# A change to a kernel

A Trainium2 kernel in Tile. Each change is traced through the code before it is run; then its result is given, and at the end why.

## The inputs

From the reference program:

~~~python
D_MODEL = 1024
BATCH = 1
SEQ = 512
DEPTH = 4
DEC_BATCH = 8
DEC_SEQ = 1
PAST_LEN = 512
PAGE_SIZE = 128
N_MIXERS = 3
N_A = (DEPTH + 2) // 3
N_B = (DEPTH + 1) // 3
N_C = DEPTH // 3
NSA_HEADS = 16
NSA_KV_HEADS = 4
NSA_GROUP = NSA_HEADS // NSA_KV_HEADS
HEAD_DIM = D_MODEL // NSA_HEADS
Q_WIDTH = NSA_HEADS * HEAD_DIM
KV_WIDTH = NSA_KV_HEADS * HEAD_DIM
NSA_IN = Q_WIDTH + 6 * KV_WIDTH + 3 * NSA_HEADS
CMP_LEN = 32
CMP_STRIDE = 16
SLC_BLOCK = 64
TOP_N = 16
WINDOW = 512
Q_BLOCK = 128
FORCE_BONUS = 1e3
ATTN_SCALE = HEAD_DIM ** -0.5
NEG_INF = -1e30
GMLP_WIDTH = D_MODEL
GMLP_GROUPS = 8
GMLP_GROUP_DIM = GMLP_WIDTH // GMLP_GROUPS
GMLP_CHUNK = 128
HGRN_EXPAND = 128
HGRN_HEADS = D_MODEL // HGRN_EXPAND
HGRN_DK = HGRN_EXPAND
HGRN_DV = D_MODEL // HGRN_HEADS
HGRN_WIDTH = HGRN_HEADS * HGRN_DK
HGRN_CHUNK = 64
FFN_HIDDEN = ((8 * D_MODEL + 3 * 256 - 1) // (3 * 256)) * 256
DEEPNORM_ALPHA = (2 * DEPTH) ** 0.25
DEEPNORM_BETA = (8 * DEPTH) ** -0.25
~~~

The reference program's inputs, by name, type and shape:

~~~text
x_prompt: float32 [1, 512, 1024]
x_sample: float32 [8, 1, 1024]
cache_cmp_kv: float32 [2, 40, 128, 2, 4, 64]
cache_slc_kv: float32 [2, 40, 128, 2, 4, 64]
cache_win_kv: float32 [2, 8, 512, 2, 4, 64]
state_hgrn: float32 [1, 8, 8, 128, 128]
page_table: int32 [8, 4]
ln_gain: float32 [4, 2, 1024]
ln_bias: float32 [4, 2, 1024]
ffn_w_in: float32 [4, 1024, 5632]
ffn_w_out: float32 [4, 2816, 1024]
nsa_w_in: float32 [2, 1024, 2608]
nsa_b_gate: float32 [2, 48]
nsa_w_cmp: float32 [2, 2, 32, 64, 64]
nsa_pe_cmp: float32 [2, 2, 32, 64]
nsa_w_out: float32 [2, 1024, 1024]
gmlp_w_in: float32 [1, 1024, 2048]
gmlp_b_in: float32 [1, 2048]
gmlp_ln_v: float32 [1, 2, 1024]
gmlp_w_sp: float32 [1, 8, 128, 128]
gmlp_b_sp: float32 [1, 8, 128]
gmlp_w_out: float32 [1, 1024, 1024]
hgrn_w_in: float32 [1, 1024, 4096]
hgrn_lb_logits: float32 [4, 1024]
hgrn_norm_gain: float32 [1, 128]
hgrn_w_out: float32 [1, 1024, 1024]
~~~

## The kernel

This version passes the check below. Parts that the changes do not touch are left out, as marked.

~~~python
from contextlib import ExitStack
import concourse.bass as bass
import concourse.tile as tile
from concourse import mybir
from concourse._compat import with_exitstack
FT = mybir.dt.float32
FR = mybir.dt.float32r
I32 = mybir.dt.int32
AF = mybir.ActivationFunctionType
OP = mybir.AluOpType
AX = mybir.AxisListType
DEPTH = 4
TP, TS = 512, 8
T = TP + TS
HS = ((0, 256), (256, 520))
ALPHA = (2 * DEPTH) ** 0.25
EPS = 1e-5
CH = (8, 7, 7)
NFF = sum(CH)
SLOTS = 38
LAG = 3
PVLAG = 2
DEFER = 0
AHEAD = 3
LN_EXP, SIGMOID, GELU, SILU = 6, 2, 10, 18
def chain(*gs):
    for g in gs:
        yield from g
def alternate(*gs):
    live = list(gs)
    while live:
        for x in list(live):
            try:
                next(x)
                yield
            except StopIteration:
                live.remove(x)
def wait(n):
    for _ in range(n):
        yield
def step(g, n):
    for _ in range(n):
        next(g, None)
def run(g):
    for _ in g:
        pass
class Weights:
    def __init__(self, net):
        self.net, self.nc = net, net.nc
        self.src, self.raw, self.hl = [], {}, {}
        self.nd = self.ncv = 0
        self.rawn, self.ahead = 3, 2
    def plan(self, aps):
        i0 = len(self.src)
        self.src += aps
        return list(range(i0, len(self.src)))
    def _dma(self):
        ap = self.src[self.nd]
        t = self.net.flat(FT)
        self.nc.sync.dma_start(t[:, :ap.shape[1]], ap)
        self.raw[self.nd] = t
        self.nd += 1
    def _conv(self):
        i = self.ncv
        while self.nd <= i:
            self._dma()
        n = self.src[i].shape[1]
        r = self.raw.pop(i)
        h, l = self.net.flat(FR), self.net.flat(FR)
        c = (n // 256) * 128
        for a, b in ((0, c), (c, n)):
            self.nc.scalar.copy(h[:, a:b], r[:, a:b])
            self.nc.vector.tensor_sub(l[:, a:b], r[:, a:b], h[:, a:b].bitcast(FT))
        self.hl[i] = (h, l)
        self.ncv += 1
    def need(self, i):
        lim = min(len(self.src), i + 1 + self.ahead)
        while self.ncv < lim:
            self._conv()
        while self.nd < min(len(self.src), self.ncv + self.rawn):
            self._dma()
        return self.hl[i]
    def done(self, i):
        del self.hl[i]
class Split:
    def __init__(self, net):
        self.net, self.h, self.l = net, {}, {}
        self.pend = {}
    def pair(self, j):
        if j not in self.h:
            self.h[j], self.l[j] = self.net.slot(FR), self.net.slot(FR)
        return self.h[j], self.l[j]
    def put(self, k, c0, c1, src):
        h, l = self.pair(k // 2)
        self.net.split(h[:, k % 2, c0:c1], l[:, k % 2, c0:c1], src)
    def put2(self, j, c0, c1, src):
        h, l = self.pair(j)
        self.net.split(h[:, :, c0:c1], l[:, :, c0:c1], src)
    def get(self, k, c0, c1):
        if c0 in self.pend:
            run(self.pend.pop(c0))
        return self.h[k // 2][:, k % 2, c0:c1], self.l[k // 2][:, k % 2, c0:c1]
class Net:
    def __init__(self, ctx, tc, a):
        self.tc, self.nc, self.a = tc, tc.nc, a
        self.cp = ctx.enter_context(tc.tile_pool(name="cp", bufs=1))
        self.gp = ctx.enter_context(tc.tile_pool(name="gp", bufs=SLOTS))
        self.sm = ctx.enter_context(tc.tile_pool(name="sm", bufs=2))
        self.pp = ctx.enter_context(tc.tile_pool(name="pp", bufs=8, space=bass.MemoryType.PSUM))
        self.W = Weights(self)
        self.x = self.cp.tile([128, 8, T], FT, name="x")
        self.X = Split(self)
        self.par = []
        self.tab = None
    def ps(self):
        return self.pp.tile([128, 512], FT, name="ps", tag="ps")
    def slot(self, dt=FT):
        return self.gp.tile([128, 2, 528], dt, name="g", tag="g")
    def flat(self, dt=FT):
        return self.slot(dt).rearrange("p a b -> p (a b)")
    def small(self, name, n, bufs=1, dt=FT):
        return self.sm.tile([128, n], dt, name=name, tag=name, bufs=bufs)
    def row(self):
        return self.sm.tile([128, 264], FT, name="row", tag="row", bufs=8)
    def setup(self):
        nc, a = self.nc, self.a
        for h in range(2):
            c0, c1 = HS[h]
            nc.scalar.dma_start(self.x[:, :, c0:c1], a["xT"][:, :, c0:c1])
        self.ones = self.cp.tile([128, 128], FT, name="ones")
        nc.gpsimd.memset(self.ones, 1.0 / 1024)
        self.ones8 = self.cp.tile([128, 128], FT, name="ones8")
        nc.gpsimd.memset(self.ones8, 1.0 / 128)
        self.eps = self.cp.tile([128, 1], FT, name="eps")
        nc.gpsimd.memset(self.eps, EPS)
        self.ident = self.cp.tile([128, 128], FT, name="ident")
        nc.scalar.dma_start(self.ident, a["ident"])
        gb = self.cp.tile([128, 9, 2, 8], FT, name="lngb")
        nc.scalar.dma_start(gb, a["ln_gb"])
        self.gb = gb
        self.gn = self.cp.tile([128, 9, 8], FT, name="lngn")
        nc.gpsimd.tensor_scalar(self.gn, gb[:, :, 0, :], -0.5, None, op0=OP.mult)
        for h in range(2):
            c0, c1 = HS[h]
            for j in range(4):
                self.X.put2(j, c0, c1, self.x[:, 2 * j:2 * j + 2, c0:c1])
    def split(self, h, l, src):
        self.nc.scalar.copy(h, src)
        self.nc.vector.tensor_sub(l, src, h.bitcast(FT))
    def spawn(self, g, rate=1.0):
        self.par.append([g, rate, 0.0])
        return g
    def tick(self):
        for x in list(self.par):
            x[2] += x[1]
            while x[2] >= 1:
                x[2] -= 1
                try:
                    next(x[0])
                except StopIteration:
                    self.par.remove(x)
                    break
    def drain(self):
        while self.par:
            self.tick()
    def mm(self, unit, nk, R, half):
        nc = self.nc
        H, L = self.W.need(unit)
        c0, c1 = HS[half]
        n = c1 - c0
        p = self.ps()
        for k in range(nk):
            s = slice(k * 128, k * 128 + 128)
            a, b = R.get(k, c0, c1)
            nc.tensor.matmul(p[:, :n], H[:, s], a, start=k == 0, stop=False)
            nc.tensor.matmul(p[:, :n], L[:, s], a, start=False, stop=False)
            nc.tensor.matmul(p[:, :n], H[:, s], b, start=False, stop=k == nk - 1)
            if k % 2:
                self.tick()
        return p
    @staticmethod
    def order(n, first, last):
        o = [(i, 0) for i in range(first)] + [(i, 1) for i in range(first)]
        for i in range(first, n - last):
            o += [(i, 0), (i, 1)]
        return o + [(i, 0) for i in range(n - last, n)] + [(i, 1) for i in range(n - last, n)]
    def ln(self, half, li, sums, pair, out):
        nc = self.nc
        c0, c1 = HS[half]
        n = c1 - c0
        yield
        pm = self.ps()
        nc.tensor.matmul(pm[:, :n], self.ones, sums[:, :n], start=True, stop=True)
        yield
        q, sq = [], []
        for j in range(4):
            xs = pair(j, c0, c1)
            if j % 2 == 0:
                sq.append(self.flat()[:, :4 * n].rearrange("p (b t) -> p b t", b=4))
            nc.vector.tensor_sub(xs, xs, pm[:, None, :n].to_broadcast([128, 2, n]))
            nc.scalar.activation(sq[-1][:, 2 * (j % 2):2 * (j % 2) + 2], xs, AF.Square)
            if j % 2:
                yield
        for j in range(2):
            q.append(self.row())
            nc.vector.tensor_reduce(q[-1][:, :n], sq[j].rearrange("p b t -> p t b"), op=OP.add, axis=AX.X)
            yield
        yield
        pv = self.ps()
        for i in range(2):
            nc.tensor.matmul(pv[:, :n], self.ones, q[i][:, :n], start=i == 0, stop=i == 1)
        y = self.row()[:, :n]
        yield
        self.guess([y], [pv[:, :n]])
        yield
        self.newton([y], [pv[:, :n]])
        for j in range(4):
            xs = pair(j, c0, c1)
            nc.vector.tensor_mul(xs, xs, y[:, None, :].to_broadcast([128, 2, n]))
            for k in (0, 1):
                kk = 2 * j + k
                nc.gpsimd.tensor_scalar(xs[:, k], xs[:, k], self.gn[:, li, kk:kk + 1],
                                        self.gb[:, li, 1, kk:kk + 1], op0=OP.mult, op1=OP.add)
# ... lines 224 to 226 left out
    def table(self, i):
        nc = self.nc
        if self.tab != i:
            self.tab = i
            nc.scalar.add_instruction(mybir.InstLoadActFuncSet(
                act_func_set_id=i, name=nc.get_next_instruction_name(), engine=mybir.EngineType.Activation))
    def guess(self, ys, vs):
        self.table(LN_EXP)
        for y, v in zip(ys, vs):
            self.nc.scalar.activation(y, v, AF.Ln, bias=self.eps[:, 0:1])
        for y in ys:
            self.nc.scalar.activation(y, y, AF.Exp, scale=-0.5)
    def newton(self, ys, vs):
        nc = self.nc
        ws = [self.row()[:, :y.shape[1]] for y in ys]
        for w, y, v in zip(ws, ys, vs):
            nc.vector.scalar_tensor_tensor(w, v, EPS, y, op0=OP.add, op1=OP.mult)
        for w, y in zip(ws, ys):
            nc.vector.tensor_mul(w, w, y)
        for w, y in zip(ws, ys):
            nc.vector.scalar_tensor_tensor(y, w, -3.0, y, op0=OP.add, op1=OP.mult)
    def xpair(self, j, c0, c1):
        return self.x[:, 2 * j:2 * j + 2, c0:c1]
    def add_sum(self, sums, m, blk, prev, n):
        s = sums[:, :n]
        if m == 1:
            self.nc.gpsimd.tensor_add(s, prev, blk)
        elif m > 1:
            (self.nc.vector if m == 7 else self.nc.gpsimd).tensor_add(s, s, blk)
    def out_proj(self, units, nk, R, scale, li, first=0, last=4, final=False):
        nc = self.nc
        X = Split(self)
# ... lines 259 to 278 left out
    def plan_ffn(self, layer):
        a = self.a
        u, j0 = [], 0
        for n in CH:
            u.append(self.W.plan([a["ffn_in"][layer, j, s].rearrange("p k c -> p (k c)")
                                  for j in range(j0, j0 + n) for s in range(2)]))
            u.append(self.W.plan([a["ffn_out"][layer, m, :, j0:j0 + n].rearrange("p k c -> p (k c)")
                                  for m in range(8)]))
            j0 += n
        return u
    def ffn(self, layer, u):
        nc = self.nc
        X = self.X
# ... lines 292 to 307 left out
    def plan_gmlp(self, layer):
        a = self.a
        f = lambda ap: ap.rearrange("p k c -> p (k c)")
        self.gm = {}
        return (self.W.plan([f(a["gmlp_in"][m]) for m in list(range(8, 16)) + list(range(8))]),
                self.W.plan([f(a["gmlp_out"][m]) for m in range(8)]))
    def gmlp(self, layer, plan):
        nc, a = self.nc, self.a
        u_in, u_out = plan
        X = self.X
# ... lines 318 to 327 left out
        V = [self.slot() for _ in range(4)]
        U = [self.slot() for _ in range(4)]
        O = Split(self)
        sums = [self.row() for h in range(2)]
        def vout(j, c0, c1, xs):
            if c1 == T:
                nc.sync.dma_start(a["gv"][:, 2 * j:2 * j + 2, :], xs[:, :, TP - c0:T - c0])
# ... lines 335 to 390 left out
    def plan_hgrn(self, layer):
        a = self.a
        f = lambda ap: ap.rearrange("p k c -> p (k c)")
        return (self.W.plan([f(a["hgrn_in"][8 * b + h]) for h in range(8) for b in (1, 3, 0, 2)]),
                self.W.plan([f(a["hgrn_out"][m]) for m in range(8)]))
    def hgrn(self, layer, plan):
        nc, a = self.nc, self.a
        u_in, u_out = plan
        X = self.X
# ... lines 400 to 422 left out
        m8 = self.sm.tile([8, 8], FT, name="m8", tag="m8", bufs=1)
# ... lines 424 to 431 left out
        O = Split(self)
        c4 = lambda ap: ap.rearrange("p (c t) -> p c t", c=4)
        sl = lambda c: slice(c * 128, c * 128 + 128)
        def sample(h, QK, FV, G, S0):
            yield from wait(4)
            pt = self.ps()
            nc.tensor.transpose(pt[:8, :128], QK[:, 1, 512:520], self.ident)
# ... lines 439 to 443 left out
            nc.vector.tensor_mul(vd[:8], m8[:, :, None].to_broadcast([8, 8, 128]),
                                 pt[:8, None, 128:256].to_broadcast([8, 8, 128]))
            yield from wait(3)
            for i in range(2):
                pp = self.ps()
# ... lines 449 to 458 left out
        def head(h, QK, FV, G, smp):
            f, v, sg, o = FV[:, 0], FV[:, 1], G[:, 0], G[:, 1]
            at = c4(attn[:, h % 2, :512])
            ZB = self.slot()
# ... lines 463 to 473 left out
                def halves(t, o0, s0):
                    ap = t[:, 0]
                    return bass.AP(tensor=ap.tensor, offset=ap.offset + o0,
                                   ap=[ap.ap[0], [s0, 2], [2 * w, n], [1, w]])
# ... lines 478 to 485 left out
            def level(i):
                p = P[i] = self.ps()
                qk = cur[i]
                for c in range(4):
                    nc.tensor.matmul(p[:, sl(c)], qk[:, 1, sl(c)], qk[:, 0, sl(c)], start=True, stop=True)
            def put(i):
                nc.vector.copy_predicated(at, mask[:, None, i, :].to_broadcast([128, 4, 128]), c4(P.pop(i)))
# ... lines 493 to 511 left out
            VK = self.slot()
            vt, kt = VK[:, 0], VK[:, 1]
            nc.scalar.copy(vt[:, :512], pv)
            nc.scalar.copy(kt[:, :512], pk)
            yield from wait(2)
            pz = self.ps()
            for c in range(4):
                nc.tensor.matmul(pz[:, sl(c)], kt[:, sl(c)], vt[:, sl(c)], start=True, stop=True)
            yield
            Z = c4(ZB[:, 0, :512])
# ... lines 522 to 525 left out
            nc.sync.dma_start(a["hp"][h], Z[:, 3])
            yield from wait(3)
            po = self.ps()
            for c in range(4):
# ... lines 530 to 536 left out
            for c0, c1 in HS:
                nc.scalar.activation(rows[c0][:, :c1 - c0], o[:, c0:c1], AF.Square)
            yield from wait(2)
            pm = {c0: self.ps() for c0, c1 in HS}
            for c0, c1 in HS:
# ... lines 542 to 557 left out
        for h in range(8):
            S0 = self.flat()[:, :1024].rearrange("p (b v) -> p b v", b=8)
            nc.gpsimd.dma_start(S0, a["hgrn_state"][:, h].rearrange("b k v -> k b v"))
            QK, FV, G = self.slot(), self.slot(), self.slot()
# ... lines 562 to 564 left out
                p = self.mm(u_in[4 * h + m], 8, X, hf)[:, :n]
                if m == 0:
                    f, k = FV[:, 0, c0:c1], QK[:, 1, c0:c1]
                    self.table(SIGMOID)
                    nc.scalar.activation(f, p, AF.Sigmoid)
                    nc.scalar.activation(k, p, AF.Sigmoid, scale=-1.0)
                    nc.vector.tensor_scalar(f, f, oml[:, h:h + 1], lb[:, h:h + 1], op0=OP.mult, op1=OP.add)
                    nc.vector.tensor_scalar(k, k, oml[:, h:h + 1], None, op0=OP.mult)
                elif m == 1:
                    self.table(SIGMOID)
                    nc.scalar.activation(G[:, 0, c0:c1], p, AF.Sigmoid)
                    nc.vector.tensor_mul(G[:, 0, c0:c1], G[:, 0, c0:c1], p)
                elif m == 2:
                    nc.scalar.copy(QK[:, 0, c0:c1], p)
                else:
                    nc.scalar.copy(FV[:, 1, c0:c1], p)
            if gen is not None:
                run(gen)
            smp = self.spawn(sample(h, QK, FV, G, S0))
            gen = self.spawn(head(h, QK, FV, G, smp))
        run(gen)
        self.out_proj(u_out, 8, O, ALPHA, 2 * layer)
    def plan_nsa(self, layer):
        a, j = self.a, layer // 3
        f = lambda ap: ap.rearrange("p k c -> p (k c)")
        return (self.W.plan([f(a["nsa_in"][j, m]) for m in range(21)]),
                self.W.plan([f(a["nsa_out"][j, m]) for m in range(8)]))
    def nsa(self, layer, plan):
        nc, a = self.nc, self.a
        u_in, u_out = plan
        lj = layer // 3
        X = self.X
        nphys = a["cache_cmp"].shape[1]
        self.W.rawn, self.W.ahead = 2, 1
        cst = self.small("ncst", 672)
        nc.scalar.dma_start(cst, a["nsa_cst"])
        tri = cst[:, :512]
        cmask = cst[:, 512:640].rearrange("p (q c) -> p q c", q=4)
        valid = cst[:, 640:641]
        m8, gm = cst[:, 641:649], cst[:, 649:653]
        brsel, hsel = cst[:48, 653:656], cst[:48, 656:672]
        ptt = self.sm.tile([1, 32], I32, name="ptt", tag="ptt", bufs=1)
        nc.scalar.dma_start(ptt, a["page_table"].rearrange("a b -> (a b)")[None, :])
        bgate = self.small("nbg", 1)
        nc.scalar.dma_start(bgate, a["nsa_bg"][lj])
        WC = [self.flat()[:, :1024].rearrange("p (l c) -> p l c", l=8) for _ in range(2)]
        for kv in range(2):
            nc.scalar.dma_start(WC[kv], a["nsa_wc"][lj, :, kv])
        kcS = self.sm.tile([128, 2, 2, 9, 32], FT, name="kcS", tag="kcS", bufs=1)
        nc.gpsimd.memset(kcS, 0.0)
        zero = self.flat()
        nc.gpsimd.memset(zero, 0.0)
        KV, PTC = self.flat(FR), self.slot(FR)
        nc.vector.tensor_copy(KV, zero)
        nc.vector.tensor_copy(PTC.rearrange("p a b -> p (a b)"), zero)
        KC = KV[:, :768].rearrange("p (g s c) -> p g s c", g=2, s=2)
        VC = KV[:, 768:1024].rearrange("p (g c) -> p g c", g=2)
        KN = self.sm.tile([128, 2, 2, 2, 8], FT, name="KN", tag="KN", bufs=1)
        Qd = self.sm.tile([128, 2, 8, 16], FT, name="Qd", tag="Qd", bufs=1)
        nc.gpsimd.memset(Qd, 0.0)
        gt = self.sm.tile([128, 4, 48], FT, name="gt", tag="gt", bufs=1)
        g3 = self.small("g3", 4)
        oT = [None] * 4
        c4 = lambda ap: ap.rearrange("p (c t) -> p c t", c=4)
        Q, K, V, F = {}, {}, {}, {}
        SG = self.slot()
        sg = SG[:, 0]
        def page(i, dst, src):
            v = nc.sync.value_load(ptt[0:1, i:i + 1], min_val=0, max_val=nphys - 1)
            nc.sync.dma_start(dst, src[bass.DynSlice(v, 1)])
        def gates():
            p = self.ps()
            for b in range(4):
                nc.tensor.transpose(p[:, b * 128:b * 128 + 128], sg[:, b * 128:b * 128 + 128], self.ident)
            M = SG[:48, 1, :128].rearrange("p (b h) -> p b h", b=8)
            nc.vector.tensor_mul(M, sg[:48, 512:520, None].to_broadcast([48, 8, 16]),
                                 hsel[:, None, :].to_broadcast([48, 8, 16]))
            yield
            p2 = self.ps()
            nc.tensor.matmul(p2[:, :3], M.rearrange("p b h -> p (b h)"), brsel, start=True, stop=True)
            nc.vector.tensor_copy(gt, c4(p)[:, :, :48])
            nc.vector.tensor_copy(g3[:, :3], p2[:, :3])
            yield
        def compress(g):
            src = a["cache_cmp"][lj].rearrange("n p g c -> n g p c")[:, g]
            A = self.flat()[:64, :592].rearrange("p (v n) -> p v n", v=2)
            B = self.flat()[:64, :592].rearrange("p (v n) -> p v n", v=2)
            for c0, c1 in ((0, 18), (18, 37)):
                cm = self.sm.tile([128, 19, 128], FT, name="cm", tag="cm", bufs=1)
                for i in range(c0, min(c1, 32)):
                    page(i, cm[:, i - c0, :], src)
                    if i % 4 == 3:
                        yield
                cv = cm.rearrange("p n (v l j) -> p n v l j", v=2, l=8)
                if c1 == 37:
                    nc.sync.dma_start(cm[:, 18, :], a["nsa_pe"][lj])
                    while (g, 0) not in F:
                        yield
                    kf = F.pop((g, 0))
                    for kv in range(2):
                        sv = kf[kv * 64:kv * 64 + 64, 0, :512].rearrange("p (n j l m) -> p n l j m", n=4, j=8, l=8)
                        for m in range(2):
                            for n in range(4):
                                eng = nc.scalar.copy if m else nc.vector.tensor_copy
                                eng(cv[m * 64:m * 64 + 64, 14 + n, kv], sv[:, n, :, :, m])
                        yield
                n = (c1 - c0) * 8
                for kv in range(2):
                    p = self.ps()
                    for l in range(8):
                        nc.tensor.matmul(p[:, :n], WC[kv][:, l], cv[:, :c1 - c0, kv, l, :], start=l == 0, stop=l == 7)
                    nc.scalar.copy(A[:, kv, c0 * 8:c1 * 8], p[:64, :n])
                    nc.scalar.copy(B[:, kv, c0 * 8:c1 * 8], p[64:, :n])
                    yield
            r = g % 2 * 64
            pet = self.small("pet", 2)[:64]
            w = lambda ap: ap.rearrange("p (b c) -> p b c", c=32)[:, :, :31]
            for kv in range(2):
                nc.vector.tensor_add(pet[:, kv:kv + 1], A[:, kv, 288:289], B[:, kv, 289:290])
                nc.vector.scalar_tensor_tensor(kcS[r:r + 64, kv, g // 2, :, :31], w(A[:, kv, :288]), pet[:, kv:kv + 1],
                                               w(B[:, kv, 1:289]), op0=OP.add, op1=OP.add)
            yield
            kc = kcS[r:r + 64, 0, g // 2, 8, :31]
            H, L = KC[:, g % 2, 0, :31], KC[:, g % 2, 1, :31]
            o = 64 - r
            nc.scalar.copy(H[r:r + 64], kc)
            nc.scalar.copy(H[o:o + 64], kc)
            nc.vector.tensor_sub(L[r:r + 64], kc, H[r:r + 64].bitcast(FT))
            nc.vector.tensor_sub(L[o:o + 64], kc, H[r:r + 64].bitcast(FT))
            p = self.ps()
            nc.tensor.transpose(p[:32, :128], kcS[:, 1, g // 2, 8, :], self.ident)
            vc = VC[:32, g % 2]
            nc.scalar.copy(vc[:, :64], p[:32, r:r + 64])
            nc.vector.tensor_sub(vc[:, 64:], p[:32, r:r + 64], vc[:, :64].bitcast(FT))
            yield
        def values(g):
            V[g] = self.slot(FR)
            for br in (1, 2):
                p = self.ps()
                kf = F.pop((g, br))
                for b in range(4):
                    nc.tensor.transpose(p[:, b * 128:b * 128 + 128], kf[:, b * 128:b * 128 + 128], self.ident)
                v = c4(V[g][:, br - 1, :512])
                nc.scalar.copy(v[:, :, :64], c4(p)[:, :, 64:])
                nc.vector.tensor_sub(v[:, :, 64:], c4(p)[:, :, 64:], v[:, :, :64].bitcast(FT))
                yield
        def attend(g):
            oT[g] = self.slot()
            D, pv, due = {}, [], []
            def defer(f):
                due.append([DEFER, f])
            def flush():
                for x in list(due):
                    if x[0] == 0:
                        x[1]()
                        due.remove(x)
                    x[0] -= 1
            def scores_cmp(qb):
                q0 = qb * 128
                p = self.ps()
                for i in range(4):
                    q = Q[g, i // 2][:, i % 2, q0:q0 + 128]
                    for s in range(2):
                        nc.tensor.matmul(p[:, 32 * i:32 * i + 192], q, KC[:, g % 2, s], start=s == 0, stop=s == 1)
                yield
                P = self.slot()
                z = P[:, 0, :128].rearrange("p (i c) -> p i c", i=4)
                t = P[:, 1, :8]
                nc.vector.tensor_add(z, p[:, :128].rearrange("p (i c) -> p i c", i=4),
                                     cmask[:, None, qb, :].to_broadcast([128, 4, 32]))
                nc.vector.tensor_reduce(t[:, :4], z, op=OP.min, axis=AX.X)
                nc.vector.tensor_sub(z, z, t[:, :4, None].to_broadcast([128, 4, 32]))
                self.table(LN_EXP)
                nc.scalar.activation(z, z, AF.Exp, scale=-1.0)
                yield
                nc.vector.tensor_reduce(t[:, 4:8], z, op=OP.add, axis=AX.X)
                nc.vector.reciprocal(t[:, 4:8], t[:, 4:8])
                nc.vector.tensor_mul(t[:, 4:8], t[:, 4:8], gt[:, qb, 4 * g:4 * g + 4])
                if qb == 0:
                    nc.vector.tensor_scalar(t[:, 4:8], t[:, 4:8], valid, None, op0=OP.mult)
                nc.vector.tensor_mul(z, z, t[:, 4:8, None].to_broadcast([128, 4, 32]))
                D[qb, 0] = z
                yield
            def scores(qb, br):
                q0, n = qb * 128, qb * 128 + 128
                nn = max(n, 256)
                kt = K[g, br]
                Ps = [self.slot(), self.slot()]
                st = self.small("nst", 8, bufs=4)
                for i in range(4):
                    p = self.ps()
                    q = Q[g, i // 2][:, i % 2, q0:n]
                    for s in range(2):
                        nc.tensor.matmul(p[:, :nn], q, kt[:, s, :nn], start=s == 0, stop=s == 1)
                    P = Ps[i // 2][:, i % 2, :n]
                    nc.vector.tensor_tensor_reduce(P, p[:, :n], tri[:, 512 - n:], 1.0, 3e38, OP.add, OP.min,
                                                   st[:, i:i + 1])
                    defer(lambda P=P, i=i: (self.table(LN_EXP), nc.scalar.activation(
                        P, P, AF.Exp, bias=st[:, i:i + 1], scale=-1.0, accum_out=st[:, 4 + i:5 + i])))
                    yield
                yield
                nc.vector.reciprocal(st[:, 4:8], st[:, 4:8])
                nc.vector.tensor_mul(st[:, 4:8], st[:, 4:8], gt[:, qb, 16 * br + 4 * g:16 * br + 4 * g + 4])
                for i in range(4):
                    P = Ps[i // 2][:, i % 2, :n]
                    nc.vector.tensor_scalar(P, P, st[:, 4 + i:5 + i], None, op0=OP.mult)
                D[qb, br] = Ps
                yield
            def mix(qb, br):
                Ps = D.pop((qb, br))
                if br == 0:
                    p = self.ps()
                    for i in range(4):
                        nc.tensor.transpose(p[:32, i * 128:i * 128 + 128], Ps[:, i], self.ident)
                    self.split(PTC[:32, 0, :512], PTC[:32, 1, :512], p[:32])
                    pv.append((VC[:, g % 2], PTC, True, False, qb))
                    yield from products(PVLAG)
                    return
                for kb in range(qb + 1):
                    p = self.ps()
                    for i in range(4):
                        nc.tensor.transpose(p[:, i * 128:i * 128 + 128],
                                            Ps[i // 2][:, i % 2, kb * 128:kb * 128 + 128], self.ident)
                    PT = self.slot(FR)
                    nc.scalar.copy(PT[:, 0, :512], p)
                    defer(lambda p=p, PT=PT: nc.vector.tensor_sub(PT[:, 1, :512], p, PT[:, 0, :512].bitcast(FT)))
                    pv.append((V[g][:, br - 1, kb * 128:kb * 128 + 128], PT, False, br == 2 and kb == qb, qb))
                    yield from products(PVLAG)
            def products(lag):
                while len(pv) > lag:
                    v, PT, start, stop, qb = pv.pop(0)
                    if start:
                        D["o"] = self.ps()
                    o = D["o"]
                    for s in range(2):
                        nc.tensor.matmul(o, v, PT[:, s, :512], start=start and s == 0, stop=stop and s == 1)
                    if stop:
                        yield
                        t = self.flat()[:64, :512]
                        nc.scalar.copy(t, o[64:])
                        w = lambda ap, e: ap.rearrange("p (i e t) -> p i e t", i=2, e=2)[:, :, e]
                        for e in range(2):
                            nc.vector.tensor_add(oT[g][64 * e:64 * e + 64, :, qb * 128:qb * 128 + 128],
                                                 w(o[:64], e), w(t, e))
                yield
            units = [(qb, br) for qb in range(4) for br in range(3)]
            late = []
            for qb, br in units:
                late.append(mix(qb, br))
                cur = scores(qb, br) if br else scores_cmp(qb)
                for _ in alternate(cur, *([late.pop(0)] if len(late) > LAG else [])):
                    flush()
                    yield
            for m in late + [products(0)]:
                for _ in m:
                    flush()
                    yield
        def sample():
            Qp = self.slot()[:, 0, :512].rearrange("p (v b c) -> p v b c", v=2, b=8)
            nc.gpsimd.memset(Qp, 0.0)
            for i in range(2):
                nc.vector.tensor_copy(Qp[:, :, i::2, 16 * i:16 * i + 16], Qd[:, :, i::2, :])
            O = self.ps()
            first = [True]
            def acc(out, l, r, stop=False):
                nc.tensor.matmul(out, l, r, start=first[0], stop=stop)
                first[0] = False
            def soft(P, n, br):
                st = self.small("sst", 4, bufs=2)
                nc.vector.tensor_reduce(st[:, 0:1], P[:, :n], op=OP.min, axis=AX.X)
                self.table(LN_EXP)
                nc.scalar.activation(P[:, :n], P[:, :n], AF.Exp, bias=st[:, 0:1], scale=-1.0, accum_out=st[:, 1:2])
                nc.vector.reciprocal(st[:, 1:2], st[:, 1:2])
                nc.vector.tensor_mul(st[:, 1:2], st[:, 1:2], g3[:, br:br + 1])
                nc.vector.tensor_scalar(P[:, :n], P[:, :n], st[:, 1:2], None, op0=OP.mult)
            def rows(br, v):
                ts = []
                for b in range(8 + AHEAD):
                    if b < 8:
                        t = self.flat()[:, :1024].rearrange("p (n c) -> p n c", n=4)
                        if br == 1:
                            for n in range(4):
                                page(4 * b + n, t[:, n, :], a["cache_slc"][lj, v])
                        else:
                            nc.sync.dma_start(t, a["cache_win"][lj, v, b])
                        ts.append(t)
                    if b >= AHEAD:
                        yield b - AHEAD, ts.pop(0)
            def begin(br):
                S = self.ps()
                for b, t in rows(br, 0):
                    kb = t.rearrange("p n (v c) -> p n v c", v=2)
                    r = b // 2 * 32
                    for v in range(2):
                        nc.tensor.matmul(S[r:r + 32], Qp[:, v, b], kb[:, :, v], start=b % 2 == 0 and v == 0,
                                         stop=b % 2 == 1 and v == 1)
                        yield
                Sn = self.ps()
                for v in range(2):
                    nc.tensor.matmul(Sn[:, :8], Qd[:, v].rearrange("p b h -> p (b h)"), KN[:, br - 1, 0, v],
                                     start=v == 0, stop=v == 1)
                for v in range(2):
                    nc.tensor.transpose(Sn[:8, 128 + 128 * v:256 + 128 * v], KN[:, br - 1, 1, v], self.ident)
                PP = self.slot()
                P, w = PP[:, 0], PP[:, 1]
                nc.scalar.copy(P[:, :512], S)
                if br == 2:
                    nc.vector.memset(P[:, 0:1], 1e30)
                nc.vector.tensor_mul(w[:, :8], Sn[:, :8], m8)
                nc.vector.tensor_reduce(P[:, 512:513], w[:, :8], op=OP.add, axis=AX.X)
                nc.vector.tensor_copy(w[:8, 16:272], Sn[:8, 128:384])
                soft(P, 513, br)
                nc.vector.tensor_scalar(w[:, :8], m8, P[:, 512:513], None, op0=OP.mult)
                D[br] = P, w
                yield
            def end(br):
                P, w = D.pop(br)
                values = rows(br, 1)
                PT = self.flat()[:, :1024].rearrange("p (n b c) -> p n b c", n=4, b=8)
                nc.gpsimd.memset(PT, 0.0)
                p = self.ps()
                for n in range(4):
                    nc.tensor.transpose(p[:, n * 128:n * 128 + 128], P[:, n * 128:n * 128 + 128], self.ident)
                p2 = self.ps()
                nc.tensor.transpose(p2[:8, :128], w[:, :8], self.ident)
                pv = p.rearrange("p (m i h) -> p m i h", i=2, h=16)
                dv = PT.rearrange("p n (m i) c -> p (n m) i c", i=2)
                for i in range(2):
                    nc.vector.tensor_copy(dv[:, :, i, 16 * i:16 * i + 16], pv[:, :, i])
                nc.scalar.copy(w[:8, 272:400], p2[:8, :128])
                yield
                acc(O[:, :256], w[:8, 272:400], w[:8, 16:272])
                for b, vb in values:
                    r = b // 2 * 32
                    for n in range(4):
                        acc(O[r:r + 32, :256], PT[:, n, b], vb[:, n])
                        yield
            def comp():
                S = self.ps()
                for v in range(2):
                    nc.tensor.matmul(S[:, :256], Qd[:, v].rearrange("p b h -> p (b h)"), kcS[:, 0, v, :8],
                                     start=v == 0, stop=v == 1)
                p = self.ps()
                for n in range(2):
                    for v in range(2):
                        nc.tensor.transpose(p[:, n * 256 + v * 128:n * 256 + v * 128 + 128],
                                            kcS[:, 1, v, 4 * n:4 * n + 4], self.ident)
                PP, VT = self.slot(), self.slot()
                b8 = lambda ap: ap.rearrange("p (b c) -> p b c", b=8)
                e, P = b8(PP[:, 0, :256]), PP[:, 1, :32]
                m = m8[:, :, None].to_broadcast([128, 8, 32])
                nc.scalar.copy(VT[:, 0, :512], p)
                nc.vector.tensor_mul(e, b8(S[:, :256]), m)
                nc.vector.tensor_reduce(P, e.rearrange("p b c -> p c b"), op=OP.add, axis=AX.X)
                yield
                soft(P, 31, 0)
                nc.vector.memset(P[:, 31:32], 0.0)
                nc.vector.tensor_mul(e, P[:, None, :].to_broadcast([128, 8, 32]), m)
                yield
                p = self.ps()
                for n in range(2):
                    nc.tensor.transpose(p[:, n * 128:n * 128 + 128], PP[:, 0, n * 128:n * 128 + 128], self.ident)
                nc.scalar.copy(VT[:, 1, :256], p[:, :256])
                yield
                D[0] = VT
            def comp_end():
                VT = D.pop(0)
                for n in range(2):
                    acc(O[:, :256], VT[:, 1, n * 128:n * 128 + 128], VT[:, 0, n * 256:n * 256 + 256], stop=n == 1)
                yield
            D = {}
            yield from begin(1)
            yield from comp()
            yield from begin(2)
            yield from end(1)
            yield from end(2)
            yield from comp_end()
            e = self.flat()
            z = e[:, :256].rearrange("p (g d) -> p g d", g=4)
            nc.vector.tensor_mul(z, O[:, :256].rearrange("p (g d) -> p g d", g=4),
                                 gm[:, :, None].to_broadcast([128, 4, 64]))
            nc.vector.tensor_reduce(e[:, 256:320], z.rearrange("p g d -> p d g"), op=OP.add, axis=AX.X)
            p = self.ps()
            nc.tensor.transpose(p[:64, :128], e[:, 256:320], self.ident)
            pv = p[:64, :128].rearrange("p (b g i e) -> p g i e b", b=8, g=4, i=2)
            for g in range(4):
                for j in range(2):
                    nc.vector.tensor_copy(oT[g][64 * j:64 * j + 64, :, 512:520], pv[:, g, :, j])
            yield
        def evac(m, h, p):
            c0, c1 = HS[h]
            n = c1 - c0
            pn = min(c1, TP) - c0
            if m == 0:
                self.table(SIGMOID)
                nc.scalar.activation(sg[:, c0:c1], p[:, :n], AF.Sigmoid, bias=bgate[:, 0:1])
                if h == 1:
                    self.spawn(gates())
                return
            g, u = divmod(m - 1, 5)
            r = g % 2 * 64
            if u < 3:
                if h == 0:
                    T_[u] = self.slot() if u < 2 else T_[1]
                    if u:
                        K[g, u] = self.slot(FR)
                kf = T_[u][:, u // 2]
                nc.scalar.copy(kf[:, c0:c1], p[:, :n])
                if h == 1:
                    nc.scalar.dma_start(a["kv"][lj, u * 4 + g], kf[:, :520])
                if u:
                    H, L = K[g, u][:, 0], K[g, u][:, 1]
                    s = slice(c0, c0 + pn)
                    nc.scalar.copy(H[:64, s], p[:64, :pn])
                    nc.vector.tensor_copy(H[64:, s], p[:64, :pn])
                    nc.vector.tensor_sub(L[:64, s], kf[:64, s], H[:64, s].bitcast(FT))
                    nc.vector.tensor_sub(L[64:, s], kf[:64, s], H[:64, s].bitcast(FT))
                    if h == 1:
                        for kv in range(2):
                            nc.vector.tensor_copy(KN[r:r + 64, u - 1, kv, g // 2], kf[64 * kv:64 * kv + 64, 512:520])
                        F[g, u] = kf
                elif h == 1:
                    F[g, 0] = T_[0]
            else:
                i = u - 3
                if h == 0:
                    Q[g, i] = self.slot(FR)
                q = Q[g, i]
                for e in range(2):
                    s, o = slice(64 * e, 64 * e + 64), slice(64 - 64 * e, 128 - 64 * e)
                    qh = q[s, e, c0:c0 + pn]
                    nc.scalar.activation(qh, p[s, :pn], AF.Copy, scale=-0.125)
                    nc.vector.scalar_tensor_tensor(q[o, e, c0:c0 + pn], p[s, :pn], -0.125, qh.bitcast(FT),
                                                   op0=OP.mult, op1=OP.subtract)
                    if h == 1:
                        nc.vector.tensor_scalar(Qd[r:r + 64, g // 2, :, 4 * g + 2 * i + e], p[s, TP - c0:T - c0], -0.125,
                                                None, op0=OP.mult)
        T_ = {}
        att = cmp = None
        for m, h in self.order(21, 4, 0):
            if m and (m - 1) % 5 == 0 and h == 0:
                cmp = self.spawn(compress((m - 1) // 5), 0.6)
            p = self.mm(u_in[m], 8, X, h)
            evac(m, h, p)
            if m and m % 5 == 0 and h == 1:
                g = m // 5 - 1
                for x in (cmp, att):
                    if x is not None:
                        run(x)
                if g < 3:
                    att = self.spawn(chain(values(g), attend(g)), 2.5)
        att, smp = chain(values(3), attend(3)), sample()
        for _ in att:
            step(smp, 1)
        O = Split(self)
        def put(half):
            c0, c1 = HS[half]
            for g in range(4):
                O.put2(g, c0, c1, oT[g][:, :, c0:c1])
            yield
# ... lines 1025 to 1028 left out
PHASES = [("nsa", 0), ("ffn", 0), ("gmlp", 1), ("ffn", 1), ("hgrn", 2), ("ffn", 2), ("nsa", 3), ("ffn", 3)]
@with_exitstack
def body(ctx, tc, a, phases=PHASES):
    net = Net(ctx, tc, a)
    ctx.enter_context(tc.manual_schedule())
    plans = [getattr(net, "plan_" + ph[0])(ph[1]) for ph in phases]
    net.setup()
    for ph, pl in zip(phases, plans):
        getattr(net, ph[0])(ph[1], pl)
    net.drain()
    tc.nc.sync.dma_start(a["yT"], net.x)
def constants(np):
    p = np.arange(128)
    s, t = p[:, None], p[None]
    big = lambda m: np.where(m, 1e30, 0.0)
    levels = [s == t] + [(s // (2 * w) == t // (2 * w)) & (s % (2 * w) < w) & (t % (2 * w) >= w)
                         for w in (1, 2, 4, 8, 16, 32, 64)]
    c, q = np.arange(32)[None, None], np.arange(4)[None, :, None]
    cmp_mask = big((c == 31) | (16 * c + 31 > q * 128 + p[:, None, None])).reshape(128, 128)
    cst = [np.zeros((128, 384)), big(t > s), cmp_mask, s >= 31, s // 16 == np.arange(8)[None],
           s % 16 // 4 == np.arange(4)[None], s // 16 == np.arange(3)[None], s % 16 == np.arange(16)[None]]
    return {"ident": np.eye(128, dtype=np.float32), "hmask": np.stack(levels, 1).astype(np.float32),
            "nsa_cst": np.concatenate([x.astype(np.float32) for x in cst], 1)}
# ... lines 1052 to 1089 left out
    def key_value(c):
        k, v = c[..., 0, :, :], c[..., 1, :, :]
        sh, nd = k.shape[:-3], len(k.shape) - 3
        k = k.reshape(sh + (128, 2, 2, 64)).transpose(tuple(range(nd)) + (nd + 2, nd + 3, nd + 1, nd))
        return np.stack([k.reshape(sh + (128, 256)), v.reshape(sh + (128, 256))], 1)
# ... lines 1095 to 1098 left out
OUTS = {"yT": (128, 8, T), "kv": (2, 12, 128, T), "gv": (128, 8, TS), "hp": (8, 128, 128), "hs": (TS, 8, 128, 128)}
def results(r):
    y = r["yT"].transpose(2, 1, 0).reshape(T, 1024)
    kv = r["kv"].reshape(2, 3, 4, 2, 64, T).transpose(1, 0, 5, 3, 2, 4)
    pages = [x[:, :TP].reshape(2, 4, 128, 2, 4, 64) for x in kv[:2]]
    new = [x[:, TP:].reshape(2, TS, 1, 2, 4, 64) for x in kv]
    out = (y[:TP].reshape(1, TP, 1024), y[TP:].reshape(TS, 1, 1024), pages[0], new[0], pages[1], new[1],
           kv[2][:, :TP].reshape(2, 1, TP, 2, 4, 64), new[2],
           r["gv"].transpose(2, 1, 0).reshape(1, TS, 1, 1024), r["hp"].reshape(1, 1, 8, 128, 128),
           r["hs"].reshape(1, TS, 8, 128, 128))
    return out
def kernel(**inputs):
    import numpy as np
    import concourse.bacc as bacc
    from concourse.bass_utils import run_bass_kernel_spmd
    nc = bacc.Bacc("TRN2", target_bir_lowering=False, num_devices=1)
    arrays, args = arrange(np, inputs), {}
    for name, x in arrays.items():
        args[name] = nc.dram_tensor(name, x.shape, mybir.dt.from_np(x.dtype), kind="ExternalInput").ap()
    for name, shape in OUTS.items():
        args[name] = nc.dram_tensor(name, shape, FT, kind="ExternalOutput").ap()
# ... lines 1120 to 1124 left out
~~~

## The check

Each version is built for the chip and then run in the instruction-level simulator with its race detector on. The run must end, and the outputs must be finite and agree with the reference within bounds. A version can fail by a data race, a semaphore race, a deadlock, NaN or inf, wrong values, a read of memory that it has not written, or a refusal by the build. The simulator fills memory that was never written with NaN and refuses most reads of bytes that still belong to an earlier tile. Tile gives a tile its slot at its first write; tiles of one tag take their slots in the order in which the code first writes them, while other ready work may be reordered; a deadlock over slots is found when the kernel is built.

## Change 1, to the kernel above

~~~diff
--- before.py
+++ after.py
@@ -20,7 +20,7 @@
 SLOTS = 38
 LAG = 3
 PVLAG = 2
-DEFER = 0
+DEFER = 1
 AHEAD = 3
 LN_EXP, SIGMOID, GELU, SILU = 6, 2, 10, 18
 def chain(*gs):
@@ -762,7 +762,7 @@
                     defer(lambda P=P, i=i: (self.table(LN_EXP), nc.scalar.activation(
                         P, P, AF.Exp, bias=st[:, i:i + 1], scale=-1.0, accum_out=st[:, 4 + i:5 + i])))
                     yield
-                yield
+                yield from wait(DEFER)
                 nc.vector.reciprocal(st[:, 4:8], st[:, 4:8])
                 nc.vector.tensor_mul(st[:, 4:8], st[:, 4:8], gt[:, qb, 16 * br + 4 * g:16 * br + 4 * g + 4])
                 for i in range(4):
@@ -798,6 +798,8 @@
                     o = D["o"]
                     for s in range(2):
                         nc.tensor.matmul(o, v, PT[:, s, :512], start=start and s == 0, stop=stop and s == 1)
+                    if lag == 0:
+                        yield
                     if stop:
                         yield
                         t = self.flat()[:64, :512]
@@ -815,7 +817,7 @@
                 for _ in alternate(cur, *([late.pop(0)] if len(late) > LAG else [])):
                     flush()
                     yield
-            for m in late + [products(0)]:
+            for m in late + [wait(DEFER), products(0)]:
                 for _ in m:
                     flush()
                     yield
~~~

### Trace

1. The hunks in order.
 - `DEFER = 0` becomes 1, so each entry `[DEFER, f]` in `due` starts at 1.
 - In `scores`, the bare `yield` before the reciprocal becomes `yield from wait(DEFER)`. It bears on `st` (tag nst, 4 bufs) and `Ps` (tag g).
 - In `products`, a `yield` follows each pair of matmuls when `lag == 0`. It bears on PSUM tile `o`.
 - The tail loop gains `wait(DEFER)` before `products(0)`. It bears on the last `PT[:, 1]`.

2. What does one flush do now? An entry with `x[0] == 1` fails `if x[0] == 0` and drops to 0; the next flush runs it and removes it. Each deferred call is therefore traced on the second flush after its `defer`. `flush()` runs once for every yield of `alternate`, whichever generator yielded.

3. Does the softmax read `st[:, 4:8]` before all four Exps are traced? Taking `scores` alone:
 - i=0: defer, yield, flush gives e0=0.
 - i=1: flush runs e0, and e1=0.
 - i=3: its flush runs e2, and e3=0.
 - `wait(1)` yields once; its flush runs e3.

 Only then comes `nc.vector.reciprocal(st[:, 4:8], st[:, 4:8])`. With a mix interleaved the flushes only become more frequent. If the mix ends, `alternate` drops it without a yield, but the two yields of `cur` still give two flushes. The lambdas bind `P` and `i` by default, and `st` belongs to its own `scores` call. The count closes exactly.

4. Can the delayed Exp meet the wrong activation table? `self.table(LN_EXP)` sits inside the lambda, so it is traced immediately before the activation, even if `evac` set SIGMOID between defer and flush. Closed by that lambda.

5. Can a product read `PT[:, 1]` before the deferred `tensor_sub` is traced, which would read unwritten bytes? Entry N-2 is appended, and `products(2)` ends in a `yield`: flush, count 0. Entry N-1 is appended and yields: flush, the sub runs. Entry N makes `len(pv) > 2`, and N-2 is popped. The write precedes the matmul by one step.
 - When N-1 is a `br == 0` mix, it too goes through `products(PVLAG)` and yields.
 - At a unit boundary the pending entry survives in `due`, and the first yield of the new `cur` flushes it.

6. And at the tail? With 12 units and LAG 3, nine mixes run inside the unit loop, leaving (3,0), (3,1), (3,2). The last entry, kb=3 of br 2, sees one flush after its append, count 0. `wait(DEFER)` yields once and the flush runs its sub. `products(0)` is a lazy generator; it then pops the remaining two entries, both with complete `PT`. `due` is empty at the end.

7. Does the new yield disturb `o`? The two remaining entries have start False; the last has stop True. After each pair there is a yield, then the old stop yield, then `nc.scalar.copy(t, o[64:])`. No other code in this generator reassigns `D["o"]` meanwhile, and each PSUM tile owns a bank, so another group's start cannot clear its bits (the Trainium skill's PSUM page: first_mm clears its own bank and quadrants).

8. Does holding mix's `p` longer exhaust the 8 banks? With `mm`: its `p`, `o`, one `scores_cmp` p across its yield, up to two mix p's (N-1 pending while N is written), one transient in `compress`: 6 as an upper count. With `sample`: `O`, `S`, plus `Sn` or the second p, beside `o`, a cmp p and one pending mix p: 6. All under 8, and every release precedes the next need in code order, so no slot cycle forms.

9. SBUF slots: `scores` keeps its six yields, so `Ps` lives are unchanged; `PT` is popped at the same entry count. Attention gains about three yields, all at the tail, when the `Ps` of earlier units are already gone and only two `PT`, `V[g]` and `t` remain in use. For g=3, `sample` gets about three more steps in place; attention takes roughly 90 steps, and `sample` by then is in `end(2)` (about steps 71 to 103) both before and after. `run(x)` still finishes attention for g<3 before the next one is spawned. `PTC` is rewritten only after its entry was popped: for qb=0 the br 2 append pops it before qb=1's split.

10. Engine legality: no operand changes; ScalarE and VectorE still read PSUM, and one PSUM input enters the `tensor_sub`. The part of `nsa` left out after `put` is not touched by the diff.

11. No fault was found. The riskiest new access is the last `PT[:, 1]` read by `products(0)`; the `wait(DEFER)` in the tail list closes it. The forecast is a pass.

Verdict before the run: it passes the check (chance of passing: 95 in 100).

### Result

The version passed the check.

## Why change 1 passed

A near version read memory that it had not written, or went out of bounds:

~~~text
RuntimeError: Attempt to read data for sbuf tensor nst_1066 (id: 80) accessed memory that's partially uninitialized
~~~

From that version to this one:

~~~diff
--- before.py
+++ after.py
@@ -21,5 +21,5 @@
 LAG = 3
 PVLAG = 2
-DEFER = 2
+DEFER = 1
 AHEAD = 3
 LN_EXP, SIGMOID, GELU, SILU = 6, 2, 10, 18
@@ -763,5 +763,5 @@
                         P, P, AF.Exp, bias=st[:, i:i + 1], scale=-1.0, accum_out=st[:, 4 + i:5 + i])))
                     yield
-                yield
+                yield from wait(DEFER)
                 nc.vector.reciprocal(st[:, 4:8], st[:, 4:8])
                 nc.vector.tensor_mul(st[:, 4:8], st[:, 4:8], gt[:, qb, 16 * br + 4 * g:16 * br + 4 * g + 4])
@@ -799,4 +799,6 @@
                     for s in range(2):
                         nc.tensor.matmul(o, v, PT[:, s, :512], start=start and s == 0, stop=stop and s == 1)
+                    if lag == 0:
+                        yield
                     if stop:
                         yield
@@ -816,5 +818,5 @@
                     flush()
                     yield
-            for m in late + [products(0)]:
+            for m in late + [wait(DEFER), products(0)]:
                 for _ in m:
                     flush()
~~~

`DEFER` sets how many flushes pass before a queued Exp is traced: an entry that starts at `DEFER` runs on flush number `DEFER` + 1, because flush runs `x[1]()` only at `x[0] == 0`. The last Exp of a `scores` call is queued just before the fourth loop yield, and it writes `st[:, 7:8]` by `accum_out=st[:, 4 + i:5 + i]`. `nc.vector.reciprocal(st[:, 4:8], st[:, 4:8])` reads that column.

With `DEFER = 1` the fourth yield takes the entry to 0. The one yield of `wait(DEFER)` gives the second flush, which traces the Exp. The reciprocal follows, so the write exists first.

The near version had `DEFER = 2` and one bare `yield` there. Unit (0, 1) runs with no mix beside it: the two flushes take the entry 2, 1, 0, and the reciprocal is traced with column 7 unwritten and columns 4 to 6 written. That fits "partially uninitialized" on `nst_1066`. The message names only the tile; the reciprocal as reader is likely.

At `DEFER = 1` the bare `yield` would give the same count, so the constant is what cures this place, and `wait(DEFER)` keeps the two in step. That Tile orders accesses as they are traced is what makes this decide; the count itself comes from the code, the unwritten-read rule from the check and the message.

On a chip. No chip run of this version is shown, and a pass in the simulator leaves that open.

The trace in hindsight. The forecast was right. Step 3 decided it: its count, e2 on the flush of i=3 and e3 on the flush of `wait(1)`, recounts correctly and covers the very tile on which the near version fell. Step 9 is false in "only two `PT`, `V[g]` and `t` remain in use": `oT[g]`, a slot of the same tag, is still written by `nc.vector.tensor_add(oT[g]...` at the tail, and the earlier `oT` slots are held as well. Its other counts hold: attention yields 91 times before and 94 after, inside 71 to 103 of `sample`. The clean build settles the bank and slot doubts of steps 8 and 9 for this version. No verdict step rested on a left-out line.

To carry over. When a change delays queued instructions by a count, recount for each reader how many flushes lie between the last queued write and the read, on the trip where no other generator adds flushes.
